# A change to a kernel

A Trainium2 kernel in raw Bass. Each change is traced through the code before it is run; then its result is given, and at the end why.

## The inputs

From the reference program:

~~~python
D_MODEL = 1024
BATCH = 1
SEQ = 512
DEPTH = 1
N_META = 16
BLOCK = 128
LEAD = BLOCK
FOX_HD = 64
FOX_HEADS = D_MODEL // FOX_HD
FOX_W = FOX_HEADS * FOX_HD
RET_HEADS = 4
RET_DK = D_MODEL // (2 * RET_HEADS)
RET_DV = 2 * RET_DK
RET_QK = RET_HEADS * RET_DK
RET_V = RET_HEADS * RET_DV
D_FF = ((8 * D_MODEL // 3 + 127) // 128) * 128
IN_SIZES = (FOX_W, FOX_W, FOX_W, FOX_HEADS, RET_QK, RET_QK, RET_V, RET_V, D_MODEL, D_MODEL)
N_IN = sum(IN_SIZES)
IN_SPLITS = [int(s) for s in np.cumsum(IN_SIZES)[:-1]]
EPS = 1e-6
GN_EPS = 1e-5
ROPE_BASE = 10000.0
FORGET_BIAS_INIT = 3.0
NEG = -1e30
_first_inputs = first_inputs
_narrow_inputs = first_inputs
DEPTH_2 = 2
GRID_W = 64
CTX_LEN = 256
HEAD_DIM = 64
NA_HEADS = 6
NA_WIN_R = 8
NA_WIN_C = 16
SG_GROUPS = 4
SG_CHUNK = 128
GQA_Q_HEADS = 6
GQA_KV_HEADS = 2
Q_BLOCK = 128
ROPE_THETA = 10000.0
D_A = NA_HEADS * HEAD_DIM
D_B = SG_GROUPS * HEAD_DIM
D_C = GQA_Q_HEADS * HEAD_DIM
D_MIX = D_A + D_B + D_C
N_MOD = 6
def setup_inputs(seed=0):
    out = dict(first_inputs(seed))
    for name, value in second_inputs(seed + 1).items():
        if name != "x":
            out[name + "_2"] = value
    return out
def setup_inputs(seed=0):
    import zlib
    import numpy as np
    out = dict(_drawn_inputs(seed))
    spreads = {}
    factors = {'b_mod_2': 4.01,
     'rpb_2': 34.637,
     'b_s_2': 35.327,
     'g_sgu_2': 39.426,
     'g_q_2': 8.0,
     'g_k_2': 8.0,
     'g_out_2': 8.0}
    for name, (base, spread) in spreads.items():
        noise = np.random.default_rng([zlib.crc32(name.encode()), seed]).standard_normal(out[name].shape)
        drawn = base * np.exp(spread * noise) if base else spread * noise
        out[name] = jnp.asarray(drawn.astype(out[name].dtype))
    for name, factor in factors.items():
        out[name] = (out[name] * factor).astype(out[name].dtype)
    return out
~~~

## The kernel

This version passes the check below. Parts that the changes do not touch are left out, as marked.

~~~python
import concourse.bass as bass
from concourse import mybir
import numpy as np
F32 = mybir.dt.float32
F32R = mybir.dt.float32r
BF16 = mybir.dt.bfloat16
U16 = mybir.dt.uint16
ACT = mybir.ActivationFunctionType
ALU = mybir.AluOpType
AX = mybir.AxisListType.X
D = 1024
KT = 8
# ... lines 13 to 15 left out
T1 = NMETA + TX
# ... lines 17 to 22 stand in the diff
NW, AHEAD = 4, 1
VEC = {}
# ... lines 25 to 29 left out
    VEC[_name] = (_n, _w)
# ... lines 31 to 36 left out
        self.sem, self.step, self.n, self.at, self.known = sem, step, 0, {}, False
    def did(self, *keys):
        self.n += self.step
        for k in keys:
            self.at[k] = self.n
        return self.sem, self.step
    def here(self, key):
        self.at[key] = self.n
    def of(self, key):
        return self.sem, self.at[key] if self.known else 0
# ... lines 47 to 49 left out
    def then_inc(self, sem, step):
        return self
class Count:
    def matmul(self, *a, **k):
        return Counted()
    def transpose(self, *a, **k):
        return Counted()
    def activation(self, *a, **k):
        return Counted()
    def tensor_tensor(self, *a, **k):
        return Counted()
    def tensor_scalar(self, *a, **k):
        return Counted()
    def scalar_tensor_tensor(self, *a, **k):
        return Counted()
    def tensor_tensor_scan(self, *a, **k):
        return Counted()
    def tensor_reduce(self, *a, **k):
        return Counted()
# ... lines 69 to 78 left out
    def dma_start(self, *a, **k):
        return Counted()
    def wait_ge(self, *a, **k):
        return None
    def preload_act_table_set(self, *a):
        return None
class Shared:
    def __init__(self, nc, A, out):
        self.nc, self.A, self.out = nc, A, out
        self.order, self.bank_of, self.slot, self.before, self.opened, self.attends = [], {}, {}, {}, {}, {}
        self.mm = Signal(nc.alloc_semaphore("matmuls"))
# ... lines 90 to 92 left out
        self.dve = Signal(nc.alloc_semaphore("vector_results"))
# ... lines 94 to 98 left out
        self.copied = [[Signal(nc.alloc_semaphore(f"copied_{x}{i}"), 16) for x in ("high", "low")] for i in range(2)]
        self.stored = Signal(nc.alloc_semaphore("stored"), 16)
        self.loads = {}
        self.PS = nc.alloc_psum_tensor("PS", [128, 8, 512], F32)
# ... lines 103 to 107 left out
    def load(self, key):
        if key not in self.loads:
            self.loads[key] = Signal(self.nc.alloc_semaphore("load_" + "_".join(map(str, key))), 16)
        return self.loads[key]
    def at(self, name, shape, dt, offset):
        assert offset % 32 == 0, (name, offset)
        size = 2 if dt in (BF16, U16) else 4
        for s in shape[1:]:
            size *= s
        assert BASE + offset + size <= 229368, (name, offset + size)
        t = self.nc.alloc_sbuf_tensor_at("r_" + name, shape, dt, offset=BASE + offset)
        return t, (offset + size + 31) // 32 * 32
    def buffers(self):
        at = self.at
# ... lines 122 to 125 left out
        self.V, p = at("V", [128, NVEC], F32, p)
# ... lines 127 to 132 left out
        self.ONES, self.BLK, self.IDF, self.PRM, self.PAX = (self.CF[:, i, :] for i in range(5))
# ... lines 134 to 136 left out
        self.SQ1, _ = at("SQ1", [128, 8, T1], F32, P0)
        self.XC1, _ = at("XC1", [128, 8, T1], F32, p)
# ... lines 139 to 142 left out
        CR1, _ = at("CR1", [128, 2, 1024], F32, p)
# ... lines 144 to 174 left out
        self.LF, _ = at("LF", [16, 5, T1], F32, P1)
# ... lines 176 to 178 left out
        self.YA, _ = at("YA", [128, 8, TX], F32, P1)
# ... lines 180 to 187 left out
        self.PAm, _ = at("PAm", [128, 3, 264], F32, p)
        self.X2, self.O, self.H3 = [None, None], [None, None], [None, None]
        self.X2[0], P4 = at("X2h", [128, 8, 768], F32R, P0)
        self.SQ2, _ = at("SQ2", [128, 8, 768], F32, P0)
        self.OT, _ = at("OT", [128, 6, 1024], F32, P0)
# ... lines 193 to 196 left out
        self.X2[1], P6 = at("X2l", [128, 8, 768], F32R, P5)
# ... lines 198 to 204 stand in the diff
        self.CR = [(CR1[:, 0, :], CR1[:, 1, :]), (CR2[:, :], CR3[:, :])]
        self.weight_slots("top", 3, TOP)
# ... lines 207 to 221 left out
        self.VT, _ = at("VT", [128, 3, 768], F32, p)
# ... lines 223 to 231 left out
    def weight_slots(self, name, n, p):
        h, p = self.at(f"W{name}h", [128, n, 1024], F32R, p)
        l, p = self.at(f"W{name}l", [128, n, 1024], F32R, p)
        for i in range(n):
            self.slots.append((name, h[:, i, :], l[:, i, :]))
        return p
    def slot_numbers(self, name):
        return [i for i, s in enumerate(self.slots) if s[0] == name]
# ... lines 240 to 245 stand in the diff
        name, h, l = self.slots[self.slot[i]]
        return h[:, 0:cols], l[:, 0:cols]
    def w_arrived(self, i):
        return self.w_in[i % NW].sem, 16 * (i // NW + 1)
    def psb(self, b, n=512, p=128):
        return self.PS[0:p, b, 0:n]
    def psb2(self, b, a, z, p=128):
        return self.PS[:, :, :].rearrange("p b n -> p (b n)")[0:p, b * 512 + a:b * 512 + z]
    def bank(self, key):
        return self.bank_of[key]
    def fence(self, name):
        return [(s, ("bar", name)) for s in (self.mm, self.act, self.dve, self.pool)]
    def plans(self):
        vec, mod = self.vec, self.mod
        act, dve = self.act, self.dve
        a_, b_, c_ = (16, 256), (272, 256), (528, 256)
        self.norms, self.ffns = {}, {}
        def add(*a):
# ... lines 264 to 280 left out
        for l in range(2):
            nb = [c_, a_, b_] if l == 0 else [a_, b_]
            add(f"a{l}", [c_, a_, b_], lambda k, c, l=l: mod(l, 1, k, c), lambda k, c, l=l: mod(l, 0, k, c),
                self.X2, 16, self.XC2, self.SQ2, self.PA, self.norms["d0"].ended if l else into_0,
                [(dve, ("mod", l, 15))])
            b = add(f"b{l}", nb, lambda k, c, l=l: vec(f"ln1g{l}", k), lambda k, c, l=l: vec(f"ln1b{l}", k),
# ... lines 287 to 297 stand in the diff
        self.latent_units = [LatentUnits(self, l) for l in range(2)]
# ... lines 299 to 330 left out
class Norm:
# ... lines 332 to 339 stand in the diff
        return 1 if self.chunks[i][0] == 528 else 0
# ... lines 341 to 343 left out
    def h(self, i, k):
        c0, n = self.chunks[i]
        return self.p.H[:, k, c0:c0 + n]
    def h4(self, i, g):
        return self.part(self.p.H, i, 4 * g, 0)
    def xc(self, i, k):
        return self.xc4(i, 0)[:, k, :] if k < 4 else self.xc4(i, 1)[:, k - 4, :]
    def xc4(self, i, g):
        return self.h4(i, g) if self.dst is None else self.part(self.XC, i, 4 * g, self.off)
    def sq4(self, i, g):
        return self.part(self.SQ, i, 4 * g, self.off)
    def to4(self, i, g, j):
        return self.part(self.dst[j], i, 4 * g, self.off)
    def rs(self, i, j):
        a = 264 * (i % 2)
        return self.p.RS[:, j, a:a + self.n(i)]
    def wide(self, x, i):
        return x.unsqueeze(1).broadcast_to([128, 4, self.n(i)])
# ... lines 362 to 377 left out
    def ends(self, c, ci=None):
# ... lines 379 to 429 left out
        two = len(qk_item(l, t)[3]) > 1
# ... lines 431 to 441 left out
    return [(t, c) for s in range(14) for t, f, c in qk_steps(l, s) if f == "mean"]
# ... lines 443 to 458 left out
    items = [((k, f, x, c), 0.345 * nk, gate(c)) for (k, x, nk), c in lagged(tiles, len(f.chunks), lag)]
# ... lines 460 to 468 left out
# ... lines 469 to 474 stand in the diff
    return out
class Group:
    def __init__(self, tiles, chunks, lead, gate):
        self.tiles, self.chunks, self.lead, self.gate = tiles, chunks, lead, gate
        self.at = {c: 0 for c in chunks}
    def due(self, ready):
        low = min(self.at.values())
# ... lines 482 to 490 left out
def woven(items, chains):
    t, pos, out = 0.0, 0, []
    at = [x[2] if x[1] is None else None for x in chains]
    todo = [list(x[0]) for x in chains]
    def ready(j):
        return j is None or (not todo[j] and at[j] is not None and at[j] <= t)
    while pos < len(items) or any(todo):
        due = [j for j in range(len(chains)) if todo[j] and at[j] is not None and at[j] <= t]
        if due:
# ... lines 500 to 506 stand in the diff
            continue
# ... lines 508 to 528 left out
    return items[max(i for i, x in enumerate(items) if x[0][0] == kind and x[0][-1] == c and (n is None or x[0][1] is n))][0]
def first_sequence(p):
    f, n1, n2 = p.ffns["f1"], p.norms["n1"], p.norms["n2"]
    items = [(("open", "top", []), 0, None)] + ffn_items(f, 4, lambda c: c, mod_steps(0))
    ends = [last_of(items, "fo", c, f) for c in (0, 1)]
# ... lines 534 to 543 left out
    chains = [(chain([n1], 0), None, 8.0), (chain([n1], 1), None, 11.0)]
# ... lines 545 to 550 left out
def projection_items(l, gate):
    items = []
    heads = head_items(l)
    for n, (s, c) in enumerate(heads):
# ... lines 555 to 557 left out
        last = all(x[0] != s for x in heads[n + 1:])
        items.append((("qk", l, s, first, last, c), 2.8, gate(c)))
    return items + [(("tick", l, 1), 0.5, None), (("tick", l, 2), 0.5, None), (("close", "latent"), 0, None)]
def second_sequence(p):
    f, n3, a = p.ffns["f2"], p.norms["n3"], p.norms["a0"]
    items = [(("open", "mixed", [(p.mm, ("branch", 1, 7, 0))]), 0, None)]
    items += [(("wo", m, c), 2.8, None) for m, c in lagged(range(8), 2, 4)]
    ends = [last_of(items, "wo", c, None) for c in (0, 1)]
# ... lines 566 to 572 left out
    chains = [(chain([n3], c), ends[c], 1.9) for c in (0, 1)] + [(chain([a], 0), done, 0.0)]
    chains += [(chain([a], c + 1), ends[2 + c], 0.8) for c in (0, 1)]
    return woven(items, chains)
def latent_sequence(p, l):
    f, b, c_, d = p.ffns[f"g{l}"], p.norms[f"b{l}"], p.norms[f"c{l}"], p.norms[f"d{l}"]
# ... lines 578 to 580 left out
    items = [("open", "top", p.fence(f"att{l}")), ("ahead", 3)] + [("of", l, ci, k) for k in order[:5]]
    items += [("early", l, m, 0) for m in (0, 1)] + [("of", l, ci, k) for k in order[5:]]
    for m in range(8):
# ... lines 584 to 591 stand in the diff
            tiles += [(("fa", f), j, 8), (("fb", f), j, 8)]
        if n < 2:
            tiles += [(("fo", f), (n, m), nj) for m in range(8)]
# ... lines 595 to 607 stand in the diff
def by_columns(x):
# ... lines 609 to 619 left out
    def __init__(self, n, h, i, half, blocks, ready, out, add=(), bias=None, keys=()):
        self.n, self.h, self.i, self.half, self.blocks, self.ready, self.keys = n, h, i, half, blocks, ready, keys
        self.out, self.add, self.bias, self.hooks, self.head_done = out, add, bias, [], False
class FoxUnits:
    def __init__(self, p):
        self.p, self.id, self.l, self.units, self.joined, self.lag, self.slots = p, "fox", None, [], True, 2, 4
# ... lines 626 to 676 left out
        self.p, self.id, self.l, self.PT, self.units, self.joined, self.lag = p, f"l{l}", l, p.PTA, [], False, 2
        self.slots = 3
        self.last, self.out_by = {}, {}
# ... lines 680 to 748 left out
    def get(self, name, idx, cols, raw=False):
# ... lines 750 to 760 left out
        order, before = self.p.order, self.p.before
# ... lines 762 to 772 left out
    def partial_sum(self, N, kind, i):
        n = len(self.partial)
        self.partial.append((kind, N.id, i))
        return n % 3, self.partial[n - 3] if n >= 3 else None
# ... lines 777 to 782 left out
class TensorE(Engine):
    def begin(self, e):
        super().begin(e)
        self.mark, self.bank, self.free, self.divided = self.p.mm, 0, [[] for _ in range(8)], False
        self.empty, self.held, self.closed, self.events = self.p.slot_numbers("base"), {}, set(), {}
        self.parts, self.turn = {}, {}
    def take(self, key, *freed, n=1, part=None):
        if self.divided:
            of = self.parts[part]
            b = of[self.turn[part] % len(of)]
            self.turn[part] += 1
        else:
            if n == 2 and self.bank % 2:
                self.bank += 1
            b = self.bank % 8
            self.bank = (b + n) % 8
        for i in range(b, b + n):
            for s, k in self.free[i]:
                self.e.wait_ge(*s.of(k))
            self.free[i] = []
        self.free[b] = list(freed)
        if n == 2:
            self.free[b + 1] = list(freed)
        self.p.bank_of[key] = b
        return b
# ... lines 808 to 812 left out
        self.divided, self.bank = False, 0
# ... lines 814 to 817 left out
    def get(self, name, idx, cols, raw=False):
# ... lines 819 to 840 left out
    def lin(self, name, idx, kt, X, off, chunks, key, freed, ready=None, first=0):
# ... lines 842 to 856 left out
    def lin_tok(self, name, g, X, tiles, key, freed, ready=None):
# ... lines 858 to 876 left out
    def tile_item(self, name, idx, kt, X, off, at, key, freed, first, last, ready=None, start=0):
# ... lines 878 to 897 left out
    def step(self, what, *a):
        p = self.p
        if what in ("fa", "fb"):
# ... lines 901 to 905 left out
        elif what == "fo":
            f, (ci, m), c = a
            j0, nj = CH[ci]
            self.tile_item(f"{f.tag}_out{ci}", (m,), nj, f.Hs, f.off, f.chunks[c], ("fo", f.tag, ci, m, c),
                           (p.dve, ("res", f.tag, ci, m, f.chunks[c][0])), *f.ends(c, ci),
                           (lambda k: [(p.pool, ("hid", f.tag, j0 + k, c))]) if m == 0 else None)
        elif what == "mean":
            self.mean(*a)
# ... lines 914 to 922 stand in the diff
            self.open_slots(*a)
# ... lines 924 to 941 left out
            self.features(p.OT, tiles, (f,), ("of", l, ci), lambda f: (p.dve, ("of", l, ci, f)),
                          lambda f: [(p.scaled_by(f)[0], ("scaled", l, tiles[-1], p.scaled_by(f)[1]))])
# ... lines 944 to 949 left out
        elif what == "qk":
            l, s, first, last, c = a
# ... lines 952 to 958 left out
    def output_item(self, l, m, c, ks):
# ... lines 960 to 962 left out
        key, ci = ("oo", l, m, c), 1 if c0 == 528 else 0
# ... lines 964 to 974 left out
# ... lines 975 to 984 stand in the diff
        b = self.take(("mean", N.id, i), (p.act, ("mean", N.id, i)))
# ... lines 986 to 990 left out
        x.then_inc(*p.mm.did(("mean", N.id, i)))
    def total(self, N, kind, i, *freed):
        p, e = self.p, self.e
        x, before = self.partial_sum(N, kind, i)
        b = self.take((kind, N.id, i), *freed)
        e.wait_ge(*p.act.of(("mean" if kind == "mu" else "square", N.id, i)))
        e.matmul(p.psb(b, N.n(i)), p.ONES, N.PA[:, x, 0:N.n(i)], start=True, stop=True).then_inc(
# ... lines 998 to 1003 stand in the diff
            e.wait_ge(*p.const_in.of("all"))
        b = self.take(("square", N.id, i), (p.act, ("square", N.id, i)))
        for g in (0, 1):
            e.wait_ge(*p.act.of(("sq", N.id, i, g)))
            x = self.quarter_sums(b, lambda k: N.sq4(i, g)[:, k, :], g, N.n(i))
        x.then_inc(*p.mm.did(("square", N.id, i)))
    def root_sum(self, N, i):
        self.total(N, "var", i, (self.p.dve, ("eps", N.id, i)))
# ... lines 1012 to 1016 left out
    def rope(self, perm, src, n, key, ready):
# ... lines 1018 to 1021 left out
        e.matmul(p.psb(b, n), perm, src, start=True, stop=True).then_inc(*p.mm.did(("rope", *key)))
    def features(self, src, tiles, cols, key, freed, ready=None):
# ... lines 1024 to 1256 left out
        A = p.latent_units[l]
# ... lines 1258 to 1276 left out
class ScalarE(Engine):
    def begin(self, e):
        super().begin(e)
        self.mark, self.logs, self.row = self.p.act, False, {}
    def split(self, i):
        p, e = self.p, self.e
        cols = p.order[i][2]
# ... lines 1284 to 1289 left out
    def fence(self, name):
        for s, k in self.p.fence(name):
            self.e.wait_ge(*s.of(k))
    def lin(self, name, idx, cols=1024):
# ... lines 1294 to 1304 left out
    def step(self, what, *a):
        p, e = self.p, self.e
        if what in ("fa", "fb"):
            f, j, c = a
            first, last = f.ends(c)
# ... lines 1310 to 1316 left out
        elif what == "fo":
            f, (ci, m), c = a
            first, last = f.ends(c, ci)
            self.begin_tile(f"{f.tag}_out{ci}", (m,), CH[ci][1] * 128, first)
            self.end_tile(f"{f.tag}_out{ci}", (m,), last)
        elif what == "mean":
            N, i = a
# ... lines 1324 to 1329 stand in the diff
                self.squares(N, i)
            self.evacuate(N, "var", "square", i)
        elif what == "root":
            self.root_norm(*a)
        elif what == "apply":
            self.apply(*a)
        elif what == "rows":
            l, = a
            e.wait_ge(*p.load(("c", l)).of("in"))
# ... lines 1339 to 1360 left out
        elif what == "qk":
            l, s, first, last, c = a
# ... lines 1363 to 1365 left out
            src = p.psb(p.bank(("qk3", l, s, c)), 256)
            if p.norms[f"a{l}"].chunks[c][0] != 528:
                src = by_rows(src)
            e.activation(p.qk_third(l, s, c), src, ACT.Copy,
                         scale=mul if g is None else 1.0).then_inc(
                *p.act.did(("qk3", l, s, c), *([("qk", l, s, 1)] if c == 0 else [("qk", l, s, 0)] if c == 2 else [])))
# ... lines 1372 to 1384 stand in the diff
        for g in (0, 1):
            if N.rms:
                for k in range(4 * g, 4 * g + 4):
                    for s, x in N.ready(i, k):
                        e.wait_ge(*s.of(x))
            else:
                e.wait_ge(*p.dve.of(("xs", N.id, i, g)))
            e.activation(N.sq4(i, g), N.h4(i, g) if N.rms else N.xc4(i, g), ACT.Square).then_inc(
                *p.act.did(("sq", N.id, i, g)))
    def log_tables(self):
        if not self.logs:
# ... lines 1396 to 1404 stand in the diff
        p, e = self.p, self.e
        e.wait_ge(*p.mm.of(("var", N.id, i)))
        if i % 2 in self.row:
# ... lines 1408 to 1413 stand in the diff
        for s, x in N.needs:
            e.wait_ge(*s.of(x))
        for g in (0, 1):
            if N.rms:
                e.wait_ge(*p.dve.of(("xn", N.id, i, 4 * g + 3)))
            else:
                e.wait_ge(*p.dve.of(("xn", N.id, i, g)))
                for k in range(4 * g, 4 * g + 4):
                    e.activation(N.xc(i, k), N.xc(i, k), ACT.Identity, bias=N.bias(k, c),
                                 scale=N.scale(k, c)).then_inc(*p.act.did(("end", N.id, i, k)))
                if N.dst is None:
                    continue
                e.wait_ge(*p.act.of(("end", N.id, i, 4 * g + 3)))
            e.activation(N.to4(i, g, 0), N.xc4(i, g), ACT.Copy).then_inc(*p.act.did(("high", N.id, i, g)))
# ... lines 1428 to 1480 left out
    def values_out(self, dst, key, n, base, meta=False):
# ... lines 1482 to 1499 left out
        e.activation(az, az, ACT.Exp, scale=-1.0).then_inc(*p.act.did("eabs"))
# ... lines 1501 to 1541 left out
        before = fox_before(which, m, i)
# ... lines 1543 to 1551 left out
        before = fox_before(which, m, i)
# ... lines 1553 to 1555 left out
    def stack(self, h):
        p, e = self.p, self.e
        m, r0, s = h // 2, 64 * (h % 2), h % 2
        q, k = p.Q[r0:r0 + 64, m % 2, :], p.K[r0:r0 + 64, m % 2, :]
        o = 64 - r0
        e.wait_ge(*p.dve.of(("scale", "q", m, 0)))
        e.wait_ge(*p.dve.of(("scale", "k", m, 1)))
        if h >= 2:
            e.wait_ge(*p.mm.of(("a", "fox", 4 * h - 5)))
        e.activation(p.QS[r0:r0 + 64, s, :], q, ACT.Copy).then_inc(*p.act.did(("sq_high", h)))
        e.activation(p.KS[r0:r0 + 64, s, :], k, ACT.Copy).then_inc(*p.act.did(("sk_high", h)))
        e.activation(p.KS[o:o + 64, s, :], k, ACT.Copy).then_inc(*p.act.did(("sk_twice", h)))
# ... lines 1568 to 1626 left out
        for br, (wg, wo, Y, S, G) in enumerate((("w_ga", "w_of", p.YAs, p.YA, p.GT),
                                                ("w_gb", "w_or", p.YBs, p.YB, p.GT2))):
# ... lines 1629 to 1702 left out
        before = qk_before(l, s, c)
# ... lines 1704 to 1722 left out
        n, A = HEADS.index(h), self.p.latent_units[l]
# ... lines 1724 to 1739 left out
        A = p.latent_units[l]
# ... lines 1741 to 1754 left out
        e.activation(o, o, ACT.Copy, scale=p.SM[:, 72 + 6 * g + i:73 + 6 * g + i]).then_inc(
            *p.act.did(("scaled", l, i, g)))
# ... lines 1757 to 1776 left out
        o, src = p.O[0][:, f, c0 - 16:c0 - 16 + n], p.psb(p.bank(("of", l, ci, f)), n)
        if n == 512 and f not in (3, 4):
            o, src = by_rows(o), by_columns(src)
        e.activation(o, src, ACT.Copy, scale=p.vec(f"gout{l}", f)).then_inc(*p.act.did(("of_high", l, ci, f)))
# ... lines 1781 to 1796 left out
class VectorE(Engine):
# ... lines 1798 to 1802 left out
        cols = p.order[i][2]
# ... lines 1804 to 1806 left out
    def fence(self, name):
        for s, k in self.p.fence(name):
            self.e.wait_ge(*s.of(k))
    def lin(self, name, idx, cols=1024):
# ... lines 1811 to 1821 left out
    def step(self, what, *a):
        p, e = self.p, self.e
        if what in ("fa", "fb"):
            f, j, c = a
            first, last = f.ends(c)
# ... lines 1827 to 1831 left out
        elif what == "fo":
            f, (ci, m), c = a
            first, last = f.ends(c, ci)
            self.begin_tile(f"{f.tag}_out{ci}", (m,), CH[ci][1] * 128, first)
            self.residual(f, ci, m, c)
            self.end_tile(f"{f.tag}_out{ci}", (m,), last)
# ... lines 1838 to 1844 stand in the diff
            self.modulation(*a)
# ... lines 1846 to 1855 left out
        elif what == "wo":
# ... lines 1857 to 1860 left out
            e.tensor_tensor(p.H[:, m, c0:c0 + 256], p.H[:, m, c0:c0 + 256], p.psb(p.bank(("mixout", m, c)), 256),
                            ALU.add).then_inc(*p.dve.did(("hmix", m, c)))
# ... lines 1863 to 1867 left out
        elif what == "qk":
            l, s, first, last, c = a
# ... lines 1870 to 1891 left out
        b0 = VEC[f"bmod{l}"][0] + m - 7
# ... lines 1893 to 1901 left out
    def newton(self, x, y, t, ready, mul, key):
        e, dve = self.e, self.p.dve
        e.wait_ge(*ready)
        e.tensor_tensor(t, y, y, ALU.mult).then_inc(*dve.did((*key, 1)))
        e.wait_ge(*dve.of((*key, 1)))
        e.scalar_tensor_tensor(t, t, -0.5 * mul, x, ALU.mult, ALU.mult).then_inc(*dve.did((*key, 2)))
        e.wait_ge(*dve.of((*key, 2)))
        e.scalar_tensor_tensor(y, t, 1.5 * mul, y, ALU.add, ALU.mult).then_inc(*dve.did((*key, 3)))
        e.wait_ge(*dve.of((*key, 3)))
    def centre(self, N, i):
# ... lines 1912 to 1914 left out
        for g in (0, 1):
            e.tensor_tensor(N.xc4(i, g), N.h4(i, g), N.wide(p.psb(b, N.n(i)), i), ALU.subtract).then_inc(
                *p.dve.did(("xs", N.id, i, g)))
    def root_norm(self, N, i):
        p, e = self.p, self.e
        x, y, t = (N.rs(i, j) for j in range(3))
        e.wait_ge(*p.act.of(("guess", N.id, i, "ln")))
        e.tensor_scalar(x, p.psb(p.bank(("var", N.id, i)), N.n(i)), N.eps, None, ALU.add).then_inc(
# ... lines 1923 to 1928 stand in the diff
        if N.rms:
            for k in range(8):
                e.scalar_tensor_tensor(N.xc(i, k), N.h(i, k), N.scale(k, 0), y, ALU.mult, ALU.mult).then_inc(
                    *p.dve.did(("xn", N.id, i, k)))
        else:
            for g in (0, 1):
                e.tensor_tensor(N.xc4(i, g), N.xc4(i, g), N.wide(y, i), ALU.mult).then_inc(
                    *p.dve.did(("xn", N.id, i, g)))
        if N.dst is not None:
            e.wait_ge(*p.act.of(("high", N.id, i, 0)))
            e.tensor_tensor(N.to4(i, 0, 1), N.xc4(i, 0), N.to4(i, 0, 0).bitcast(F32), ALU.subtract).then_inc(
                *p.dve.did(("low", N.id, i, 0)))
    def gated(self, f, j, c):
# ... lines 1942 to 1945 left out
        e.tensor_tensor(x, x, p.psb(p.bank(("fb", f.tag, j, c)), f.chunks[c][1]), ALU.mult).then_inc(
# ... lines 1947 to 1967 left out
        e.scalar_tensor_tensor(hk, p.psb(p.bank(("oo", l, m, c)), n), p.mod(l, 2, m, 1 if c0 == 528 else 0), hk,
                               ALU.mult, ALU.add).then_inc(*p.dve.did(("ores", l, m, c0)))
# ... lines 1970 to 1992 left out
    def values_out(self, dst, key, n, base, meta=False):
# ... lines 1994 to 2050 left out
        var, y, w = p.AG[:, h, :, 1], p.AY[:, 0, h, :], p.AY[:, 1, h, :]
# ... lines 2052 to 2121 left out
    def stack(self, h):
        p, e = self.p, self.e
        m, r0, s = h // 2, 64 * (h % 2), h % 2
        o = 64 - r0
        e.wait_ge(*p.act.of(("sk_high", h)))
        e.tensor_tensor(p.KL[o:o + 64, s, :], p.K[r0:r0 + 64, m % 2, :], p.KS[r0:r0 + 64, s, :].bitcast(F32),
                        ALU.subtract).then_inc(*p.dve.did(("sk_low", h)))
# ... lines 2129 to 2137 left out
        before = fox_before(which, m, i)
# ... lines 2139 to 2224 left out
    def lows(self, src, Y, key, high):
        p, e = self.p, self.e
        for k in range(8):
            e.wait_ge(*p.act.of((*high, k)))
            e.tensor_tensor(Y[1][:, k, :], src[:, k, :], Y[0][:, k, :].bitcast(F32), ALU.subtract).then_inc(
                *p.dve.did((*key, k)))
    def mix(self):
        p, e = self.p, self.e
        for br, (wg, wo, Y, S, G) in enumerate((("w_ga", "w_of", p.YAs, p.YA, p.GT),
                                                ("w_gb", "w_or", p.YBs, p.YB, p.GT2))):
# ... lines 2235 to 2396 left out
class PoolE(Engine):
# ... lines 2398 to 2400 left out
    def fence(self, name):
        for s, k in self.p.fence(name):
            self.e.wait_ge(*s.of(k))
    def step(self, what, *a):
        p, e = self.p, self.e
        if what == "fb":
# ... lines 2407 to 2409 left out
            e.wait_ge(*p.act.of(("hid_high", f.tag, j, c)))
# ... lines 2411 to 2416 stand in the diff
                self.fence("mix")
                e.dma_start(p.CS[:, :, :], p.A["rope1"]).then_inc(*p.load(("rope1",)).did("in"))
                e.wait_ge(*p.load(("rope1",)).of("in"))
# ... lines 2420 to 2428 left out
    def vectors(self, l):
# ... lines 2430 to 2435 stand in the diff
        p, e = self.p, self.e
        e.wait_ge(*p.act.of(("high", N.id, i, 1)))
        e.tensor_tensor(N.to4(i, 1, 1), N.xc4(i, 1), N.to4(i, 1, 0).bitcast(F32), ALU.subtract).then_inc(
            *p.pool.did(("low", N.id, i, 1)))
    def rope(self, dst, cos, key):
        p, e = self.p, self.e
        e.wait_ge(*p.mm.of(("rope", *key)))
        e.tensor_tensor(dst, dst, cos, ALU.mult).then_inc(*p.pool.did(("cos", *key)))
# ... lines 2444 to 2447 left out
    def retention(self):
# ... lines 2449 to 2453 left out
        e.dma_start(p.DT[:, :, :], p.A["decay"]).then_inc(*p.load(("decay",)).did("in"))
# ... lines 2455 to 2490 left out
    def stack(self, h):
        p, e = self.p, self.e
        m, r0, s = h // 2, 64 * (h % 2), h % 2
        o = 64 - r0
        e.wait_ge(*p.act.of(("sq_high", h)))
        e.wait_ge(*p.pool.so_far())
        e.tensor_tensor(p.QS[o:o + 64, s, :], p.Q[r0:r0 + 64, m % 2, :], p.QS[r0:r0 + 64, s, :].bitcast(F32),
                        ALU.subtract).then_inc(*p.pool.did(("sq_low", h)))
        e.wait_ge(*p.act.of(("sk_high", h)))
        e.wait_ge(*p.pool.so_far())
        e.tensor_tensor(p.KL[r0:r0 + 64, s, :], p.K[r0:r0 + 64, m % 2, :], p.KS[r0:r0 + 64, s, :].bitcast(F32),
                        ALU.subtract).then_inc(*p.pool.did(("sk_low", h)))
# ... lines 2503 to 2560 left out
    def bias_add(self, A, h):
# ... lines 2562 to 2565 left out
        e.wait_ge(*p.load(("bm", A.l)).of("in"))
        e.tensor_tensor(b, b, p.BM[:, :], ALU.add).then_inc(*p.pool.did(("bias", A.id, h)))
    def gate_scale(self, l, i):
# ... lines 2569 to 2571 left out
        e.wait_ge(*p.load(("gs", l)).of("in"))
        e.tensor_tensor(p.ZV[:, i, :], p.ZV[:, i, :], p.GS[:, :], ALU.mult).then_inc(*p.pool.did(("zn", l, i)))
    def group_scale(self, l, i):
# ... lines 2575 to 2578 left out
        e.tensor_scalar(o, o, p.SM[:, 78 + i:79 + i], None, ALU.mult).then_inc(*p.pool.did(("scaled", l, i, 1)))
    def latent_attention(self, l):
        p = self.p
        self.fence(f"qkv{l}")
        self.latent_low_keys(l, 6)
# ... lines 2584 to 2589 stand in the diff
        for i in range(4):
# ... lines 2591 to 2602 left out
class SyncE(Engine):
    def weight(self, i):
        p, e = self.p, self.e
        name, idx, cols, raw = p.order[i]
        src = p.A[name]
        for j in idx:
            src = src[j]
# ... lines 2610 to 2668 left out
def _consts():
# ... lines 2670 to 2689 left out
    rope1 = np.stack([np.concatenate([c, c]), np.concatenate([-s, s])], 1).astype(f)
# ... lines 2691 to 2696 left out
    rope2 = np.stack([np.tile(np.cos(ang), (2, 1)), np.tile(np.sin(ang) * sg, (2, 1))], 1).astype(f)
    lg = np.log1p(-np.exp2(-5.0 - np.arange(4)))
# ... lines 2699 to 2707 stand in the diff
        return np.ascontiguousarray(w.reshape(k // 128, 128, n // 128, 128).transpose(2, 1, 0, 3)).reshape(
# ... lines 2709 to 2713 left out
    def cols(v):
        return v.reshape(-1, 128).T
# ... lines 2716 to 2767 left out
    for l in range(2):
# ... lines 2769 to 2771 left out
        put(f"gout{l}", cols(i["g_out_2"][l]))
        for n in ("ln1_g", "ln1_b", "ln2_g", "ln2_b"):
# ... lines 2774 to 2779 stand in the diff
    from concourse.bass_utils import run_bass_kernel_spmd
# ... lines 2781 to 2790 left out
~~~

## The check

Each version is built for the chip and then run in the instruction-level simulator with its race detector on. The run must end, and the outputs must be finite and agree with the reference within bounds. A version can fail by a data race, a semaphore race, a deadlock, NaN or inf, wrong values, a read of memory that it has not written, or a refusal by the build. The simulator fills memory that was never written with NaN and refuses most reads of bytes that still belong to an earlier tile.

## Change 1, to the kernel above

~~~diff
--- before.py
+++ after.py
@@ -17,6 +17,7 @@
 NFF = 22
 CH = [(0, 8), (8, 7), (15, 7)]
 ALPHA = (2 * 2) ** 0.25
+MOMENTS = ["b0", "d0", "b1"]
 EPS = [1e-6, 1e-6 / ALPHA ** 2, 1e-5, 0.0]
 BASE = 16512
 TOP = 188256
@@ -198,7 +199,11 @@
         self.XC2, _ = at("XC2", [128, 8, 768], F32, P5)
         assert CR2e <= P5
         self.PA, p = at("PA", [128, 3, 264], F32, P6)
-        self.TM3, _ = at("TM3", [128, 3, 264], F32, p)
+        self.TM3, pm = at("TM3", [128, 3, 264], F32, p)
+        self.MS, pm = at("MS", [128, 2, 128], F32, pm)
+        self.WM, pm = at("WM", [128, 2, 8, 64], F32, pm)
+        self.MB, pm = at("MB", [128, 2, 32], F32, pm)
+        assert pm <= TOP
         CR3, p = at("CR3", [128, 1024], F32, p)
         self.JK, p = at("JK", [128, 1024], F32, p)
         assert p <= TOP
@@ -240,6 +245,9 @@
     def vec(self, name, k=0):
         a = VEC[name][0] + k
         return self.V[:, a:a + 1]
+    def vec8(self, N):
+        a = VEC[f"ln{1 if N.id[0] == 'b' else 2}b{N.id[1]}"][0]
+        return self.V[:, a:a + 8]
     def mod(self, l, part, k, c):
         return self.MOD[:, l, part * 8 + k, c:c + 1]
     def w(self, i, cols):
@@ -287,11 +295,13 @@
                     None, 16, None, self.SQ2, self.PA, lambda i, k, l=l, nb=nb: [(dve, ("ores", l, k, nb[i][0]))], [])
             n = add(f"c{l}", nb, lambda k, c, l=l: mod(l, 4, k, c), lambda k, c, l=l: mod(l, 3, k, c), self.X2, 16,
                     self.XC2, self.SQ2, self.PA, b.ended, [(dve, ("mod", l, 39))])
+            b.pair(n)
             g = Ffn(f"g{l}", self.X2, 16, nb, self.H3, self.TM3, n,
                     lambda m, c0, l=l: mod(l, 5, m, 1 if c0 == 528 else 0))
             self.ffns[g.tag] = g
             add(f"d{l}", nb, lambda k, c, l=l: vec(f"ln2g{l}", k), lambda k, c, l=l: vec(f"ln2b{l}", k), None, 16,
                 None, self.SQ2, self.PA, residual(g.tag, nb), [])
+        self.norms["d0"].pair(self.norms["a1"])
         self.sequences = [first_sequence(self), second_sequence(self), latent_sequence(self, 0),
                           latent_sequence(self, 1)]
         self.fox_units = FoxUnits(self)
@@ -332,8 +342,18 @@
     def __init__(self, p, id, chunks, scale, bias, dst, off, XC, SQ, PA, ready, needs):
         self.id, self.chunks, self.scale, self.bias, self.dst, self.off = id, chunks, scale, bias, dst, off
         self.XC, self.SQ, self.PA, self.ready, self.needs, self.p = XC, SQ, PA, ready, needs, p
-        self.rms = bias is None
+        self.rms, self.then = bias is None, None
         self.eps = 1e-6 / ALPHA ** 2 if id[0] in "bd" else 1e-6
+    def pair(self, N):
+        self.then = N
+        m, s = MOMENTS.index(self.id) % 2, self.p.MB
+        self.WM = self.p.WM[:, m]
+        self.b1, self.b2 = s[:, m, 0:8], s[:, m, 8:16]
+        self.bmean, self.bvar = s[:, m, 16:17], s[:, m, 17:18]
+    def weights(self, k, cross):
+        return self.WM[:, k, 32 * cross:32 * cross + 32]
+    def row(self, i, k):
+        return self.sq4(i, 1)[:, k, :]
     def n(self, i):
         return self.chunks[i][1]
     def cond(self, i):
@@ -469,6 +489,11 @@
 def chain(norms, i):
     out = []
     for N in norms:
+        if N.then is not None:
+            out += [(("mean", N, i), 1.0, 0.9), (("centre", N, i), 0.5, 4.0), (("square", N, i), 1.8, 1.5),
+                    (("root", N, i), 1.7, 7.0), (("second", N, i), 0.0, 5.0), (("both", N, i, 0), 0.0, 5.0),
+                    (("both", N, i, 1), 0.0, 7.0)]
+            continue
         if not N.rms:
             out += [(("mean", N, i), 1.0, 0.9), (("centre", N, i), 0.5, 4.0)]
         out += [(("square", N, i), 1.0, 0.9), (("root", N, i), 0.5, 8.5 if N.dst is None else 7.5 if N.rms else 9.0)]
@@ -500,7 +525,7 @@
             j = min(due, key=lambda j: at[j])
             s, took, later = todo[j].pop(0)
             out.append(s)
-            if s[0] == "root":
+            if s[0] == "root" and s[1].then is None:
                 out.append(("apply", *s[1:]))
             t += took
             at[j] = t + later
@@ -584,8 +609,13 @@
         items.append(("oo", l, m, 0))
         if l == 0:
             items.append(("of", l, 0, order[m]))
+        if m in (2, 5):
+            items.append(("moments", b, m == 5))
     items = [(x, 2.8 if x[0] == "oo" else 0.5, None) for x in items]
     items += [(("oo", l, m, c), 2.8, None) for c in range(1, nc) for m in range(8)]
+    if l == 0:
+        items[-2:-2] = [(("moments", d, False), 0, None)]
+        items.append((("moments", d, True), 0, None))
     tiles = []
     for n, (j0, nj) in enumerate(CH):
         for j in range(j0, j0 + nj):
@@ -595,13 +625,12 @@
     items.append(Group(tiles, range(nc), 5, lambda c: c))
     items += [(("fo", f, (2, m), c), 2.4, None) for c in range(nc) for m in range(8)]
     items += [(("ahead", AHEAD), 0, None), (("close", "top"), 0, None)]
-    chains = [(chain([b, c_], c), ("oo", l, 7, c), 2.0) for c in range(nc)]
+    chains = [(chain([b], c), ("oo", l, 7, c), 2.0) for c in range(nc)]
     ends = [("fo", f, (2, 7), c) for c in range(nc)]
     if l == 0:
-        a = p.norms["a1"]
         items.append((("open", "latent", [(p.mm, ("fo", "g0", 2, 7, 2))]), 0, None))
         items += projection_items(1, lambda c: 3 + c)
-        chains += [(chain([d, a], c), ends[c], 2.0) for c in range(nc)]
+        chains += [(chain([d], c), ends[c], 2.0) for c in range(nc)]
         return woven(items, chains)
     chains += [(chain([d], c), ends[c], 2.0) for c in range(nc)]
     return woven(items, chains)
@@ -914,9 +943,17 @@
         elif what == "centre":
             self.centre(*a)
         elif what == "square":
-            self.square(*a)
+            if a[0].then is None:
+                self.square(*a)
+            else:
+                self.squares(*a)
         elif what == "root":
-            self.root_sum(*a)
+            if a[0].then is None:
+                self.root_sum(*a)
+            else:
+                self.root_sums(*a)
+        elif what == "moments":
+            self.moments(*a)
         elif what == "mod":
             self.finished(self.get("wmod", a, 1024, True))
         elif what == "open":
@@ -975,10 +1012,10 @@
         if 2 in ks:
             t.then_inc(*p.mm.did(key, ("w", u)))
             self.finished(u)
-    def quarter_sums(self, b, src, g, n):
+    def quarter_sums(self, b, src, g, n, weights=None):
         for k in range(4):
-            x = self.e.matmul(self.p.PS[32 * k:32 * k + 32, b, 0:n], self.p.ONES[:, 0:32], src(k), start=g == 0,
-                              stop=g == 1)
+            w = self.p.ONES[:, 0:32] if weights is None else weights(4 * g + k)
+            x = self.e.matmul(self.p.PS[32 * k:32 * k + 32, b, 0:n], w, src(k), start=g == 0, stop=g == 1)
         return x
     def mean(self, N, i):
         p, e = self.p, self.e
@@ -998,6 +1035,47 @@
             *p.mm.did((kind, N.id, i)))
     def centre(self, N, i):
         self.total(N, "mu", i, (self.p.dve, ("xs", N.id, i, 1)))
+    def moments(self, N, last):
+        p, e = self.p, self.e
+        key = ("bvar" if last else "bmean", N.id)
+        b = self.take(key, (p.dve, key))
+        if last:
+            e.wait_ge(*p.dve.of(("bsquare", N.id)))
+        e.matmul(p.psb(b, 8), p.ONES, N.b2 if last else p.vec8(N), start=True, stop=True).then_inc(*p.mm.did(key))
+    def squares(self, N, i):
+        p, e = self.p, self.e
+        n = N.n(i)
+        b = self.take(("square", N.id, i), (p.act, ("square", N.id, i)))
+        c = self.take(("cross", N.id, i), (p.act, ("cross", N.id, i)))
+        e.wait_ge(*p.dve.of(("weights", N.id)))
+        for g in (0, 1):
+            e.wait_ge(*p.dve.of(("xs", N.id, i, g)))
+            x = self.quarter_sums(c, lambda k: N.xc(i, 4 * g + k), g, n, lambda k: N.weights(k, 1))
+            if g == 1:
+                x.then_inc(*p.mm.did(("cross", N.id, i)))
+            e.wait_ge(*p.act.of(("sq", N.id, i, g)))
+            x = self.quarter_sums(b, lambda k: N.sq4(i, g)[:, k, :], g, n, lambda k: N.weights(k, 0))
+        x.then_inc(*p.mm.did(("square", N.id, i)))
+    def root_sums(self, N, i):
+        p, e = self.p, self.e
+        n = N.n(i)
+        xc, before = self.partial_sum(N, "crosses", i)
+        xs, before = self.partial_sum(N, "squares", i)
+        ss, sc = N.PA[:, xs, 0:n], N.PA[:, xc, 0:n]
+        one, two = p.MS[:, 0, :], p.MS[:, 1, :]
+        b = self.take(("var", N.id, i), (p.dve, ("eps", N.id, i)))
+        e.wait_ge(*p.act.of(("square", N.id, i)))
+        if N.then.id[0] == "c":
+            e.wait_ge(*p.load(("msel", int(N.id[1]))).of("in"))
+        e.matmul(p.psb(b, n), one, ss, start=True, stop=True).then_inc(*p.mm.did(("var", N.id, i)))
+        b = self.take(("gz", N.id, i), (p.dve, ("gzr", N.id, i)))
+        e.wait_ge(*p.act.of(("cross", N.id, i)))
+        e.matmul(p.psb2(b, 0, n), one, sc, start=True, stop=True)
+        e.matmul(p.psb2(b, 256, 256 + n), two, ss, start=True, stop=True).then_inc(
+            *p.mm.did(("gz", N.id, i), ("squares", N.id, i)))
+        b = self.take(("gbz", N.id, i), (p.dve, ("twice", N.id, i)))
+        e.matmul(p.psb(b, n), two, sc, start=True, stop=True).then_inc(
+            *p.mm.did(("gbz", N.id, i), ("crosses", N.id, i)))
     def square(self, N, i):
         p, e = self.p, self.e
         if N.id == "n1":
@@ -1324,6 +1402,15 @@
             self.evacuate(N, "mu", "mean", i)
         elif what == "centre":
             self.squares(*a)
+        elif what == "square" and a[0].then is not None:
+            N, i = a
+            self.evacuate(N, "crosses", "cross", i, 1.0 / 1024)
+            self.evacuate(N, "squares", "square", i, 1.0 / 1024)
+        elif what == "second":
+            self.second_root(*a)
+            self.first_applied(*a)
+        elif what == "both":
+            self.second_applied(*a)
         elif what == "square":
             N, i = a
             if N.rms:
@@ -1372,13 +1459,13 @@
             self.end_tile(f"w2_{nm}", (l, m), last)
         elif what == "tick":
             self.tick(*a)
-    def evacuate(self, N, kind, key, i):
+    def evacuate(self, N, kind, key, i, scale=32.0):
         p, e = self.p, self.e
         x, before = self.partial_sum(N, kind, i)
         e.wait_ge(*p.mm.of((key, N.id, i)))
         if before:
             e.wait_ge(*p.mm.of(before))
-        e.activation(N.PA[:, x, 0:N.n(i)], p.psb(p.bank((key, N.id, i)), N.n(i)), ACT.Copy, scale=32.0).then_inc(
+        e.activation(N.PA[:, x, 0:N.n(i)], p.psb(p.bank((key, N.id, i)), N.n(i)), ACT.Copy, scale=scale).then_inc(
             *p.act.did((key, N.id, i)))
     def squares(self, N, i):
         p, e = self.p, self.e
@@ -1396,9 +1483,11 @@
             self.e.preload_act_table_set("natural_log_exp_and_others")
             self.logs = True
     def guess(self, y, x, eps, key):
+        self.guess_of(y, x, self.p.vec("eps", EPS.index(eps)), key)
+    def guess_of(self, y, x, eps, key):
         e, act = self.e, self.p.act
         self.log_tables()
-        e.activation(y, x, ACT.Ln, bias=self.p.vec("eps", EPS.index(eps))).then_inc(*act.did((*key, "ln")))
+        e.activation(y, x, ACT.Ln, bias=eps).then_inc(*act.did((*key, "ln")))
         e.wait_ge(*act.of((*key, "ln")))
         e.activation(y, y, ACT.Exp, scale=-0.5).then_inc(*act.did(key))
     def root_norm(self, N, i):
@@ -1408,6 +1497,32 @@
             e.wait_ge(*p.dve.of(self.row[i % 2]))
         self.row[i % 2] = ("xn", N.id, i, 7 if N.rms else 1)
         self.guess(N.rs(i, 1), p.psb(p.bank(("var", N.id, i)), N.n(i)), N.eps, ("guess", N.id, i))
+        if N.then is not None:
+            e.wait_ge(*p.mm.of(("gz", N.id, i)))
+            e.activation(N.row(i, 0), p.psb2(p.bank(("gz", N.id, i)), 0, N.n(i)), ACT.Square).then_inc(
+                *p.act.did(("gz2", N.id, i)))
+    def second_root(self, N, i):
+        self.e.wait_ge(*self.p.dve.of(("var2", N.id, i)))
+        self.guess_of(N.row(i, 3), N.row(i, 2), N.bvar, ("guess2", N.id, i))
+    def first_applied(self, N, i):
+        p, e = self.p, self.e
+        for g in (0, 1):
+            e.wait_ge(*p.dve.of(("xn", N.id, i, g)))
+            for k in range(4 * g, 4 * g + 4):
+                e.activation(N.h(i, k), N.h(i, k), ACT.Identity, bias=N.bias(k, 0), scale=N.scale(k, 0)).then_inc(
+                    *p.act.did(("end", N.id, i, k)))
+    def second_applied(self, N, i, g):
+        p, e = self.p, self.e
+        M = N.then
+        c = M.cond(i)
+        for s, x in M.needs:
+            e.wait_ge(*s.of(x))
+        e.wait_ge(*p.dve.of(("xn", M.id, i, g)))
+        for k in range(4 * g, 4 * g + 4):
+            e.activation(M.xc(i, k), M.xc(i, k), ACT.Identity, bias=M.bias(k, c), scale=M.scale(k, c)).then_inc(
+                *p.act.did(("end", M.id, i, k)))
+        e.wait_ge(*p.act.of(("end", M.id, i, 4 * g + 3)))
+        e.activation(M.to4(i, g, 0), M.xc4(i, g), ACT.Copy).then_inc(*p.act.did(("high", M.id, i, g)))
     def apply(self, N, i):
         p, e = self.p, self.e
         c = N.cond(i)
@@ -1838,7 +1953,16 @@
         elif what == "centre":
             self.centre(*a)
         elif what == "root":
-            self.root_norm(*a)
+            if a[0].then is None:
+                self.root_norm(*a)
+            else:
+                self.first_root(*a)
+        elif what == "second":
+            self.second_root(*a)
+        elif what == "both":
+            self.second_applied(*a)
+        elif what == "moments":
+            self.moments(*a)
         elif what == "apply":
             self.apply(*a)
         elif what == "mod":
@@ -1923,6 +2047,72 @@
             *p.dve.did(("eps", N.id, i)))
         e.wait_ge(*p.dve.of(("eps", N.id, i)))
         self.newton(x, y, t, p.act.of(("guess", N.id, i)), 1.0, ("rsqrt", N.id, i))
+    def moments(self, N, last):
+        p, e, dve = self.p, self.e, self.p.dve
+        key = ("bvar" if last else "bmean", N.id)
+        e.wait_ge(*p.mm.of(key))
+        e.tensor_reduce(N.bvar if last else N.bmean, p.psb(p.bank(key), 8), AX, ALU.add).then_inc(*dve.did(key))
+        e.wait_ge(*dve.of(key))
+        if not last:
+            e.tensor_scalar(N.b1, p.vec8(N), N.bmean, None, ALU.subtract).then_inc(*dve.did(("b1", N.id)))
+            e.wait_ge(*dve.of(("b1", N.id)))
+            e.tensor_tensor(N.b2, N.b1, N.b1, ALU.mult).then_inc(*dve.did(("bsquare", N.id)))
+            return
+        e.tensor_scalar(N.bvar, N.bvar, N.then.eps, None, ALU.add).then_inc(*dve.did(("bvar2", N.id)))
+        e.wait_ge(*p.load(("moments", N.id)).of("in"))
+        w = N.WM[:, :, 16:32]
+        e.tensor_tensor(w, w, w, ALU.mult).then_inc(*dve.did(("gg", N.id)))
+        w = N.WM[:, :, 48:64]
+        e.tensor_tensor(w, w, N.b1.unsqueeze(2).broadcast_to([128, 8, 16]), ALU.mult).then_inc(
+            *dve.did(("weights", N.id)))
+    def first_root(self, N, i):
+        p, e, dve = self.p, self.e, self.p.dve
+        n = N.n(i)
+        x, r, t = (N.rs(i, j) for j in range(3))
+        u, gzr, v = (N.row(i, j) for j in range(3))
+        k = lambda s: (s, N.id, i)
+        e.wait_ge(*p.act.of(("guess", N.id, i, "ln")))
+        e.tensor_scalar(x, p.psb(p.bank(k("var")), n), N.eps, None, ALU.add).then_inc(*dve.did(k("eps")))
+        e.wait_ge(*dve.of(k("eps")))
+        self.newton(x, r, t, p.act.of(("guess", N.id, i)), 1.0, ("rsqrt", N.id, i))
+        b = p.bank(k("gz"))
+        gz, ggzz = p.psb2(b, 0, n), p.psb2(b, 256, 256 + n)
+        e.wait_ge(*p.act.of(k("gz2")))
+        e.tensor_tensor(u, ggzz, u, ALU.subtract).then_inc(*dve.did(k("gvar")))
+        e.wait_ge(*dve.of(k("gvar")))
+        e.tensor_tensor(u, u, r, ALU.mult).then_inc(*dve.did(k("gvar_r")))
+        e.wait_ge(*p.mm.of(k("gbz")))
+        e.wait_ge(*dve.of(k("gvar_r")))
+        e.scalar_tensor_tensor(u, p.psb(p.bank(k("gbz")), n), 2.0, u, ALU.mult, ALU.add).then_inc(
+            *dve.did(k("twice")))
+        e.wait_ge(*dve.of(k("twice")))
+        e.tensor_tensor(v, u, r, ALU.mult).then_inc(*dve.did(k("var2")))
+        e.tensor_tensor(gzr, gz, r, ALU.mult).then_inc(*dve.did(k("gzr")))
+        self.scaled_by_root(N, i, 0, r)
+    def scaled_by_root(self, N, i, g, r):
+        e = self.e
+        e.tensor_tensor(N.xc4(i, g), N.xc4(i, g), N.wide(r, i), ALU.mult).then_inc(*self.p.dve.did(("xn", N.id, i, g)))
+    def second_root(self, N, i):
+        p, e, dve = self.p, self.e, self.p.dve
+        x, r, t = (N.rs(i, j) for j in range(3))
+        v, y = N.row(i, 2), N.row(i, 3)
+        e.tensor_scalar(x, v, N.bvar, None, ALU.add).then_inc(*dve.did(("eps2", N.id, i)))
+        self.scaled_by_root(N, i, 1, r)
+        e.wait_ge(*dve.of(("eps2", N.id, i)))
+        self.newton(x, y, t, p.act.of(("guess2", N.id, i)), 1.0, ("rsqrt2", N.id, i))
+    def second_applied(self, N, i, g):
+        p, e, dve = self.p, self.e, self.p.dve
+        M = N.then
+        e.wait_ge(*p.act.of(("end", N.id, i, 4 * g + 3)))
+        e.scalar_tensor_tensor(M.xc4(i, g), N.h4(i, g), N.bmean, N.wide(N.row(i, 1), i), ALU.subtract,
+                               ALU.subtract).then_inc(*dve.did(("xs", M.id, i, g)))
+        e.wait_ge(*dve.of(("xs", M.id, i, g)))
+        e.tensor_tensor(M.xc4(i, g), M.xc4(i, g), N.wide(N.row(i, 3), i), ALU.mult).then_inc(
+            *dve.did(("xn", M.id, i, g)))
+        if g == 1:
+            e.wait_ge(*p.act.of(("high", M.id, i, 0)))
+            e.tensor_tensor(M.to4(i, 0, 1), M.xc4(i, 0), M.to4(i, 0, 0).bitcast(F32), ALU.subtract).then_inc(
+                *dve.did(("low", M.id, i, 0)))
     def apply(self, N, i):
         p, e = self.p, self.e
         y = N.rs(i, 1)
@@ -2411,6 +2601,10 @@
             e.tensor_tensor(hl, f.tm(c), hh.bitcast(F32), ALU.subtract).then_inc(*p.pool.did(("hid", f.tag, j, c)))
         elif what == "apply":
             self.lows(*a)
+        elif what == "both":
+            N, i, g = a
+            if g == 1:
+                self.lows(N.then, i)
         elif what == "bar":
             self.bar(*a)
             if a[0] == "mix":
@@ -2430,6 +2624,13 @@
         p, e = self.p, self.e
         for c in (0, 1):
             e.dma_start(p.CR[l][c], p.A["c"][:, c, :]).then_inc(*p.load(("c", l)).did("in"))
+    def moments(self, l):
+        p, e = self.p, self.e
+        self.fence(f"att{l}")
+        e.dma_start(p.MS[:, :, :], p.A["msel"]).then_inc(*p.load(("msel", l)).did("in"))
+        for j in ((0, 1), (2,))[l]:
+            e.dma_start(p.WM[:, j % 2].rearrange("p k (x c) -> p k x c", c=32), p.A["wmom"][j]).then_inc(
+                *p.load(("moments", MOMENTS[j])).did("in"))
     def lows(self, N, i):
         if N.dst is None:
             return
@@ -2584,6 +2785,7 @@
         self.bias_load(p.latent_units[l], 0)
         self.attention(p.latent_units[l])
         self.bar(f"att{l}")
+        self.moments(l)
     def program(self, e):
         self.begin(e)
         p = self.p
@@ -2699,9 +2901,11 @@
     df = (np.arange(T1)[None, :] - np.arange(128)[:, None]).astype(np.float64)
     decay = np.where(df[:, None, :] >= 0, np.exp(lg[None, :, None] * np.maximum(df, 0)[:, None, :]), 0.0)
     decay = (decay * 128.0 ** -0.5).astype(f)
+    msel = np.zeros((128, 2, 128), f)
+    msel[q % 32 < 16, 0], msel[q % 32 >= 16, 1] = 1.0 / 16, 1.0 / 16
     wmask = np.where(_window()[2], 0.0, -1e30).astype(f).reshape(128, 768)
     return {"cf": cf, "cb": cb, "sel": sel,
-            "rope1": rope1, "rope2": rope2, "decay": decay, "wmask": wmask}
+            "rope1": rope1, "rope2": rope2, "decay": decay, "wmask": wmask, "msel": msel}
 def _layout(i):
     def fm(w):
         k, n = w.shape
@@ -2774,6 +2978,10 @@
             put(n.replace("_", "") + str(l), cols(i[n + "_2"][l]))
         put(f"bs{l}", i["b_s_2"][l].T)
     a["vec"] = v
+    g = np.stack([cols(i[f"ln{n}_g_2"][l]) for n, l in ((1, 0), (2, 0), (1, 1))])
+    g = np.broadcast_to(g[:, :, :, None, None], (3, 128, 8, 2, 32)).copy()
+    g[:, :, :, 0, 0:16] = 1.0
+    a["wmom"] = g
     return a
 def kernel(**inputs):
     import concourse.bacc as bacc
~~~

### Trace

1. The diff, hunk by hunk.
- `MOMENTS` names b0, d0, b1.
- `MS`, `WM`, `MB` are placed after `TM3`, `MS` and `WM` over `CR3`/`JK`, with an assert against `TOP`.
- `vec8` takes eight columns of `V`.
- `b.pair(n)` and `d0.pair(a1)` set `then`, `WM`, `b1`, `b2`, `bmean`, `bvar`; `row` is scratch in `sq4(i, 1)`.
- `chain` gets steps mean, centre, square, root, second, both 0, both 1; `woven` adds no "apply" for them.
- The latent sequence gets "moments" items and shorter chains.
- TensorE: `moments`, `squares` (two banks), `root_sums` (three banks), `quarter_sums` weights.
- ScalarE: `evacuate` scale, `guess_of`, `second_root`, `first_applied`, `second_applied`.
- VectorE: `moments`, `first_root`, `second_root`, `second_applied`.
- Pool: lows at "both" g=1; DMAs of `msel` and `wmom`.
- Host: `msel`, `wmom`.

2. Space. With p the end of `PA`: `TM3` 3168, `MS` 1024, `WM` 4096, `MB` 256, so pm = p + 8544, against p + 8192 for `JK`. That is 352 bytes more under the same assert; the base offset is left out, so the total cannot be formed. `MS` and `WM` overlap `CR3` and `JK`. The Pool DMAs wait `fence(f"att{l}")` on four engines. Where layer 1's modulation and the latent slots lie is left out; no conflict is shown.

3. Are the weights right? `g[:, :, :, 0, 0:16] = 1.0`, the rest g. DVE squares `WM[:, :, 16:32]` to g² and multiplies `48:64` by b1. Columns are therefore 1, g², g, g·b1. PE gives rows 32k..32k+15 and 32k+16..32k+31 of each quarter. Evacuation scales by 1/1024, and `msel` has 1/16 over 16 equal rows in four quarters, which gives a mean. The old factor agrees: 32·32/1024 = 1 for ONES of 1/1024.

4. Is the second variance right? With z centred and r the first root, h − mean(h) = r(gz − mean gz) + b1. The code forms u = mean(g²z²) − mean(gz)², then u·r + 2·mean(g·b1·z), then times r, then adds `bvar` with eps. This matches, since b1 has mean zero. `xs` is (h − bmean) − gz·r. The values are right.

5. The bank "gz" takes two matmuls with start=True at columns 0..255 and 256..511. The PSUM page of the Trainium skill says that a first matmul clears written-bits over the bank, not data. Neither accumulates, so both halves stand. ACT reads the bank for `gz2`; DVE waits `gz2` before it reads `ggzz`, and the bank is freed on `gzr`, later still. No collision there. "var" is read by ACT, then by DVE after the "ln" count.

6. Do PA slots agree? ACT takes mu at "mean", crosses and squares at "square"; PE takes mu at "centre", crosses and squares at "root". One chunk uses slots 0, 1, 2. A chain reaches root about 10 units after its start, while oo chunks are 22.4 apart and fo chunks 19.2, so the orders agree. Between paired chunks slot reuse waits `("mu", …)`, `("squares", …)` or `("crosses", …)`, each attached to the last matmul that reads that slot.

7. Could `row` collide with X2h? `SQ2` and `X2h` both start at P0, so rows 0 to 3 are the bytes of X2h tiles 4 to 7. High g=0 touches tiles 0 to 3. High g=1 comes after ACT waits `("xn", M.id, i, 1)`, which is after both reads of rows 1 and 3. The earlier PE read of `sq4` precedes "gz", which ACT awaits. Closed.

8. Do ACT and DVE block each other? DVE "second": eps2, xn g=1, then newton waits guess2. ACT "second": waits var2, issues guess2, then waits xn 0 and 1. DVE "both" 0 waits end 3; ACT "both" 0 waits xn M 0. DVE "both" 1 ends by waiting high 0, already issued. `self.row` for chunk 2 waits xn 1 of chunk 0, long issued. No cycle.

9. First reads of new bytes. `MS`: PE waits load msel for "c"; d0 follows on the same queue. `WM`: DVE waits load moments, PE waits weights. `b1` and `bmean` are each followed by an explicit dve wait. `bvar` is covered by later newton waits, as counts only rise.

10. DVE reads of its own results. In `first_root` gvar, gvar_r and twice each have a wait before their reader. The end is var2 (writes row 2), gzr, xn 0. `second_root` then starts with `e.tensor_scalar(x, v, N.bvar, None, ALU.add)`, where v is row 2. Is there a wait on `("var2", N.id, i)` between? The last dve wait printed is for "twice", one increment below var2. The wait on eps2 follows the read. ACT awaits var2, but DVE awaits nothing from ACT before this read.

11. Could an item in between cover it? For b0 chunk 1 the 5.0 units between root and second hold oo items of chunk 2 and a "moments" item of d0. The DVE step of the oo items is a residual add on a PE result. PE's takes there wait on banks used eight takes earlier, so the oo items carry back no count at or above var2; the "moments" item does cover chunk 1, since DVE waits there for its own later `bmean`, but a chunk with only oo items in between has no such wait. Some waits of those steps are left out. By contrast row 1 (gzr) is covered, because eps2's count is above it.

12. Does queue order suffice? The VectorE page of the Trainium skill says the drain does not make a same-engine read-after-write safe and that a semaphore is needed; it also measures that one intervening operation removes staleness, and gzr and xn 0 intervene. So the value would probably be right on silicon, but no semaphore orders it. Every other printed DVE dependence is covered by an explicit wait, its own as in `newton` or one on a later count.

13. Weighing: arithmetic, banks, slots and waits between engines hold. The one access without an ordering wait is the read of row 2 in VectorE `second_root`, on every paired chunk where nothing in between waits. The forecast is a data race, with doubt over hidden waits and how the detector treats one queue.

Verdict before the run: it fails with a data race (chance of passing: 40 in 100).

### Result

The version failed with a data race.

~~~text
RaceCondition: Single-core race (core 0)
READ(r_SQ2_114) without proper synchronization with prior op WRITE(r_SQ2_114) which is DVE instruction #1705, but this READ is only synchronized with DVE instructions through #1704.
Prior Instruction I-39824 : DVE TensorTensor wait:S[vector_results]>=1444 out=[dt.float32@r_SQ2_114_set+5120:[[6144, 128], [1, 256]]] in=[dt.float32@r_SQ2_114_set+3584:[[6144, 128], [1, 256]], dt.float32@r_RS_57_set+528:[[1584, 128], [1, 256]]] op=AluOpType.mult  update:S[vector_results]++1
Current Instruction I-39839 : DVE TensorScalarPtr out=[dt.float32@r_RS_57_set:[[1584, 128], [1, 256]]] in=[dt.float32@r_SQ2_114_set+5120:[[6144, 128], [1, 256]], dt.float32@r_MB_126_set+17:[[64, 128], [1, 1]]] op0=AluOpType.add reverse0=False op1=AluOpType.bypass reverse1=False apply_transpose=False is_tensor_scalar_addr=False is_scalar_tensor_tensor=False is_tensor_tensor_scan=False negate_second_output=False  update:S[vector_results]++1
~~~

## Trying a fix

Step 10 found this fault: instruction 1705 is `var2`, writing `row(i, 2)` of b0's first chunk at 6*768+512 = 5120, and the `eps2` read follows with only `twice`, number 1704, awaited. The repair must wait for `var2` immediately before that read.

~~~diff
--- before.py
+++ after.py
@@ -2097,4 +2097,5 @@
         x, r, t = (N.rs(i, j) for j in range(3))
         v, y = N.row(i, 2), N.row(i, 3)
+        e.wait_ge(*dve.of(("var2", N.id, i)))
         e.tensor_scalar(x, v, N.bvar, None, ALU.add).then_inc(*dve.did(("eps2", N.id, i)))
         self.scaled_by_root(N, i, 1, r)
~~~

The added wait counts `var2` before `eps2` reads row 2, for all three paired norms. `var2` is already issued by `first_root` on the same engine and needs nothing later, so the wait closes no cycle; it adds no increment and no bytes. Row 1 is covered by the later `eps2` wait, and the other printed reads have waits. A second race in layer 1 or a numerical miss hidden by the first stop remains possible, but passing is likelier. Chance of passing: 83 in 100.

The patched version passed the check.

The run confirms that the one wait removes the reported race and that no second fault was hidden. The patched version was not run on a chip. The patch cures the fault; it gives up only the freedom to start the `eps2` read before `var2` completes. "must wait for `var2` immediately before that read" is too narrow: a wait at the end of `first_root` would order the pair too.

## Why change 1 failed

The deciding rule is the one that the message prints: the READ needs VectorE itself synchronized through the instruction that wrote the bytes; the Trainium skill's VectorE page agrees that the automatic drain after each op does not make a same-engine read-after-write safe. The page also measures that one intervening DVE operation removes the staleness, and the printed code issues "gzr" and "xn" between writer and reader. Wrong bytes on a chip are therefore unlikely though not guaranteed absent; not run there. Before the change each of these norms took its own root in `root_norm`, which waits on "eps" before `newton`.

The trace in hindsight. The forecast was right, and step 10 decided it.

Recounted: 3168 + 1024 + 4096 + 256 = 8544 against 8192, a difference of 352; the message's offsets count elements, and 3584 = 4 · 768 + 512 is row 0 at column 512, the chunk that starts at 528 less the offset of 16. One number is false: step 11 gives 5.0 units between root and second, but `(("root", N, i), 1.7, 7.0)` with `at[j] = t + later` leaves 7.0; the 5.0 is the delay after second. The step's conclusion does not rest on it.

Step 11 rested partly on left-out waits and took b0's chunk 1; the result settles that none covered the reported pair, which lies in b0's first chunk. Step 13's doubt about how the detector treats one queue is settled for this pair: queue order between these two VectorE instructions does not count. Step 2's total stayed open, but the build was reached and passed. The patched version's pass bears out steps 3 and 4 on the values within the check's bounds.

To carry over. When a change splits one VectorE computation into two schedule steps, check that a wait on VectorE that covers the first step's write, or an explicit drain on VectorE, stands between that write and the second step's first read of it. The wait may be for the write's own semaphore count, for a later one, or for a result of another engine that itself waited for the write; a wait by another engine on that count alone does not order VectorE with itself.
